# A change to a kernel

A Trainium2 kernel in raw Bass. Each change is traced through the code before it is run; then its result is given, and at the end why.

## The inputs

From the reference program:

~~~python
D_MODEL = 1024
BATCH = 1
SEQ = 256
DEPTH = 2
DEC_BATCH = 8
DEC_SEQ = 8
PAST_LEN = 2048
PAGE_SIZE = 128
D_MIX = D_MODEL
D_A = D_MIX // 2
N_A = 64
H_A = D_A // N_A
D_B = D_MIX - D_A
H_B = 4
DK_B = D_B // H_B
R_W = 64
R_A = 64
R_G = 128
RWKV_COLS = 3 * D_A + R_W + R_A + R_G
MLSTM_COLS = 4 * D_B + 2 * H_B
IN_COLS = RWKV_COLS + MLSTM_COLS
RWKV_SPLITS = [D_A, 2 * D_A, 3 * D_A, 3 * D_A + R_W, 3 * D_A + R_W + R_A]
MLSTM_SPLITS = [2 * D_B, 3 * D_B, 4 * D_B, 4 * D_B + H_B]
CONV_W = 4
CHUNK = 64
D_FF = 2816
ALPHA = (2.0 * DEPTH) ** 0.25
BETA = (8.0 * DEPTH) ** -0.25
LN_EPS = 1e-5
GN_EPS = 64e-5
MH_EPS = 1e-6
kernel_name = 'hymba_rwkv7_mlstm_macaron_deepnorm_step'
~~~

The reference program's inputs, by name, type and shape:

~~~text
x_prompt: float32 [1, 256, 1024]
x_sample: float32 [8, 8, 1024]
state_shift: float32 [2, 8, 1792]
state_wkv: float32 [2, 8, 8, 64, 64]
state_conv: float32 [2, 8, 3, 1024]
state_C: float32 [2, 8, 4, 128, 128]
state_n: float32 [2, 8, 4, 128]
state_m: float32 [2, 8, 4]
ffn1_wg: float32 [2, 1024, 2816]
ffn1_wu: float32 [2, 1024, 2816]
ffn1_wd: float32 [2, 2816, 1024]
ln1_g: float32 [2, 1024]
ln1_b: float32 [2, 1024]
w_in: float32 [2, 1024, 3848]
mu_shift: float32 [2, 1792]
w0: float32 [2, 512]
w2: float32 [2, 64, 512]
a0: float32 [2, 512]
a2: float32 [2, 64, 512]
g2: float32 [2, 128, 512]
k_k: float32 [2, 512]
k_a: float32 [2, 512]
r_k: float32 [2, 8, 64]
gn_g: float32 [2, 512]
gn_b: float32 [2, 512]
conv_w: float32 [2, 4, 1024]
conv_b: float32 [2, 1024]
i_bias: float32 [2, 4]
f_bias: float32 [2, 4]
mh_g: float32 [2, 512]
w_out: float32 [2, 1024, 1024]
ln2_g: float32 [2, 1024]
ln2_b: float32 [2, 1024]
ffn2_wg: float32 [2, 1024, 2816]
ffn2_wu: float32 [2, 1024, 2816]
ffn2_wd: float32 [2, 2816, 1024]
ln3_g: float32 [2, 1024]
ln3_b: float32 [2, 1024]
~~~

## The kernel

This version passes the check below. Parts that the changes do not touch are left out, as marked.

~~~python
import math
from contextlib import ExitStack
import concourse.bass as bass
from concourse import mybir
ALU = mybir.AluOpType
ACT = mybir.ActivationFunctionType
F32 = mybir.dt.float32
F32R = mybir.dt.float32r
AX_X = mybir.AxisListType.X
P = 128
NEG = -1e30
E_HALF = math.exp(-0.5)
class Signal:
    def __init__(self, sem, n, head=0):
        self.sem, self.n, self.head = sem, n, head
    def by(self, L, k):
        return L * self.n + (self.head + k)
def hymba_kernel(nc, I, O):
    DEPTH, DM, FF = I["ffn1_wg"].shape
    TP = I["x_prompt"].shape[1]
    SB, ST, _ = I["x_sample"].shape
    TS = SB * ST
    T = TP + TS
    HA, NA = I["state_wkv"].shape[2:4]
    HB, DK = I["state_C"].shape[2:4]
    CW = I["conv_w"].shape[1]
    DA, DB = HA * NA, HB * DK
    RW = I["w2"].shape[1]
    ALPHA = (2.0 * DEPTH) ** 0.25
    LN_EPS, GN_EPS, MH_EPS = 1e-5, 64e-5, 1e-6
    KSCALE = DK ** -0.5
    KT = DM // P
    NFF = FF // P
# ... lines 34 to 37 left out
    NRW = 3 * NJ + 2
    NQK = 2 * DB // P
    NIN = NQK + 2 * HB + NRW
    TV, TO, TR = NQK, NQK + HB, NQK + 2 * HB
    RCOLS = I["mu_shift"].shape[1]
    GCOL = RCOLS + 4 * DB
    LEAD = CW - 1
    SEG = LEAD + ST
    S0C = LEAD + TP
    W = S0C + SB * SEG
    NTT = 3
    TT = [(0, P), (P, P), (2 * P, TS)]
    assert T == 320 and TP == 2 * P and NA == CH == TS and 2 * NA == P == DK and RW == CH and KT == 8 and ST == 8
# ... lines 51 to 67 stand in the diff
        def sb(name, shape, dt=F32):
            return ctx.enter_context(nc.sbuf_tensor(name, shape, dt))
        def signal(name, n, head=0):
            return Signal(ctx.enter_context(nc.semaphore(name)), n, head)
        raw = sb("raw", [P, RS, KT * P])
        whi = sb("whi", [P, RS, KT * P], F32R)
        wlo = sb("wlo", [P, RS, KT * P], F32R)
        x = sb("x", [P, KT, T])
        with ExitStack() as split:
            xh = split.enter_context(nc.sbuf_tensor("xh", [P, KT, T], F32R))
            xl = split.enter_context(nc.sbuf_tensor("xl", [P, KT, T], F32R))
# ... lines 79 to 102 left out
        with ExitStack() as hidden:
            hh = hidden.enter_context(nc.sbuf_tensor("hh", [P, NFF, T], F32R))
            hl = hidden.enter_context(nc.sbuf_tensor("hl", [P, NFF, T], F32R))
# ... lines 106 to 108 left out
        def area(at, *dims, rows=P, of=scratch):
            n = math.prod(dims)
            assert at + n <= of.shape[1], (at, dims)
# ... lines 112 to 116 left out
        FB = 16000 + RCOLS + 2 * DB
        silu = area(FB, 2, T)
        hval = area(FB + 2 * T, 2, T)
# ... lines 120 to 126 left out
        proj = area(0, NIN, W)
        zflat = z[:, :, :].rearrange("p a b -> p (a b)")
        A0 = NIN * W
# ... lines 130 to 190 left out
        snew = z[:, :, :].rearrange("p a b -> p (a b)")[:, 0:SB * NJ * NA].rearrange(
            "p (b j n) -> p b j n", b=SB, j=NJ)
        s0sum = area(15872, NJ, 2, 2, TS, rows=NA)
        wkv_out = area(0, SB, NJ, 2, NA, rows=NA)
        pwkv_out = area(15872, NJ, 2, NA, rows=NA)
        yr = area(21632, NCH, NJ, NA)
        yc = area(10752, NCH, NJ, NA)
# ... lines 198 to 204 stand in the diff
        ident_ready = signal("ident_ready", 0, 1)
        consts = signal("consts", 0, 1)
        rows_in = signal("rows_in", 0, 16 * NTT)
        x_turned = signal("x_turned", 0, KT)
        x0_ready = signal("x0_ready", 0, KT)
        x0_hi = signal("x0_hi", 0, KT)
        x_ready = signal("x_ready", 3 * KT, KT)
# ... lines 212 to 230 left out
        proj_ready = signal("proj_ready", NIN, RS)
# ... lines 232 to 312 left out
        NSTEP = sum(NLV)
# ... lines 314 to 355 left out
        def seqs(ap):
            s = ap.shape
            names = " ".join(f"q{i}" for i in range(len(s) - 1))
            return ap.rearrange(f"{names} (b t) -> {names} b t", t=ST)
        def hist(ap):
            s = ap.shape
# ... lines 362 to 364 left out
        def bcast(ap, dim, n):
            sh = list(ap.shape)
# ... lines 367 to 395 left out
        def turn(pe, out, src):
            rows = src.shape[0]
            if tuple(src.shape) == (P, P):
                return pe.transpose(out, src, ident[:, :])
            return pe.matmul(out, src, ident[0:rows, 0:rows], start=True, stop=True)
# ... lines 401 to 435 left out
        def tensor_mixers(pe, L):
            pe.wait_ge(proj_ready.sem, proj_ready.by(L, NIN))
            pe.wait_ge(n0_ready.sem, n0_ready.by(L, 1))
            pe.wait_ge(cols_ready.sem, cols_ready.by(L, 1))
            for n in range(NRW):
                src = proj[:, TR + n, S0C - SEG:W].rearrange("p (s t) -> p s t", t=SEG)[:, :, SEG - 1]
                last = pe.transpose(bank[4 + n // 4][0:SB + 1, (n % 4) * P:(n % 4 + 1) * P], src, ident[:, :])
# ... lines 443 to 589 left out
            for c in range(NCH):
# ... lines 591 to 606 left out
                turns = S0_TURNS.get(c, ((), (), ()))
                for b in turns[0]:
# ... lines 609 to 614 left out
                for b in turns[1]:
# ... lines 616 to 634 left out
                for b in turns[2]:
# ... lines 636 to 703 left out
        def copy_ends(act, L):
            act.activation(ends[:, :, :, :], proj[:, 0:NQK, S0C - SEG:W].rearrange(
                "p n (s t) -> p n s t", t=SEG)[:, :, :, SEG - LEAD:SEG], ACT.Copy)
            act.activation(seqs(vs[:, :, :]), hist(proj[:, TV:TO, :])[:, :, :, LEAD:SEG],
                           ACT.Copy).then_inc(ends_ready.sem, 1)
# ... lines 709 to 717 left out
        def copy_ends_out(act, L):
            act.wait_ge(ends_turned.sem, ends_turned.by(L, 1))
            for i in range(2):
                last = act.activation(ctail[:, i * 512:(i + 1) * 512], bank[4 + i][0:LEAD * (SB + 1), :], ACT.Copy)
            last.then_inc(ends_out.sem, 1)
        def copy_keys_values(act, L, n):
            rows = TT[n][1]
            act.wait_ge(kv_turned.sem, kv_turned.by(L, n + 1))
            act.activation(kt[0:rows, n, :, :], bank[4][0:rows, :].rearrange("p (h d) -> p h d", h=HB), ACT.Copy)
            act.activation(va[0:rows, n, :, 0:DK], bank[5][0:rows, :].rearrange("p (h d) -> p h d", h=HB),
                           ACT.Copy).then_inc(kv_ready.sem, 1)
        def copy_gate_columns(act, L):
            act.wait_ge(n0_turned.sem, n0_turned.by(L, 1))
            act.activation(n0[:, :, :], bank[6][:, 0:SB * HB].rearrange("p (b h) -> p b h", b=SB),
                           ACT.Copy).then_inc(n0_ready.sem, 1)
            act.wait_ge(cols_turned.sem, cols_turned.by(L, 1))
            for n in range(NTT):
                rows = TT[n][1]
                src = bank[7][0:rows, n * 4 * HB:(n + 1) * 4 * HB].rearrange("p (q h) -> p q h", q=4)
                act.activation(cols[0:rows, n, 0, :], src[:, 0, :], ACT.Copy)
                last = act.activation(cols[0:rows, n, 1:4, :], src[:, 1:4, :], ACT.Exp)
            last.then_inc(cols_ready.sem, 1)
        def scalar_mixers(act, L):
            act.wait_ge(tail_turned.sem, tail_turned.by(L, 1))
            for i in range(4):
                n = min(512, RCOLS - i * 512)
                last = act.activation(tail[:, i * 512:i * 512 + n], bank[4 + i][0:SB + 1, 0:n], ACT.Copy)
            last.then_inc(tail_ready.sem, 1)
            for n in range(NTT):
# ... lines 747 to 757 left out
                for g in range(2):
                    last = act.activation(num[0:rows, n, 2 * g:2 * g + 2, :], bank[3 + g][0:rows, 0:2 * (DK + 1)]
                                          .rearrange("p (h d) -> p h d", h=2), ACT.Copy)
# ... lines 761 to 772 left out
            act.activation(nrow[:, :], bank[5][0:HB + SB * HB, 0:P], ACT.Copy).then_inc(nrow_ready.sem, 1)
# ... lines 774 to 794 left out
            for j in range(NJ):
                last = act.activation(gg[:, j, :], bank[j][:, 0:T], ACT.Copy)
# ... lines 797 to 807 left out
            for q in range(2):
                part = slice(q * CH, (q + 1) * CH)
                last = act.activation(zv[part, :, :, 1 - q, :], rm[part, 2 * NJ:3 * NJ, :].rearrange(
                    "p j (c t) -> p j c t", t=CH), ACT.Copy)
            last.then_inc(zv_ready.sem, 1)
            act.activation(yb[:, :, :], yb_new[:, :, :], ACT.Copy).then_inc(yb_moved.sem, 1)
            act.wait_ge(ab_ready.sem, ab_ready.by(L, 1))
            act.wait_ge(k_ready.sem, k_ready.by(L, 1))
            for i, (of_v, c) in enumerate(TURNS):
                act.wait_ge(turned.sem, turned.by(L, i + 1))
                act.activation((uv if of_v else bkt)[:, c, :, :, :].rearrange("p j s t -> p (j s t)"),
                               bank[4 + i % 4][:, :], ACT.Copy).then_inc(turned_out.sem, 1)
            for n, (lv, c) in enumerate(LEVELS):
                act.wait_ge(x_mm.sem, x_mm.by(L, n + 1))
                if lv < NLV[c] - 1:
                    last = act.activation(xi[:, c, :, :], bank[2 + n % 2][:, :].rearrange(
                        "p (j s) -> p j s", j=NJ), ACT.Copy)
                if lv:
                    last = act.activation(xti[:, c, :, :], bank[4 + n % 2][:, :].rearrange(
                        "p (j s) -> p j s", j=NJ), ACT.Copy)
                last.then_inc(x_copied.sem, 1)
            for c in range(NCH):
                if c == NPC:
                    act.wait_ge(s0_mm.sem, s0_mm.by(L, 1))
                    for g in range(2):
                        last = act.activation(s0sum[:, 2 * g:2 * g + 2, :, :, :].rearrange("p j q s t -> p (j q s t)"),
                                              bank[6 + g][0:NA, :], ACT.Copy)
                    last.then_inc(s0sum_ready.sem, 1)
                act.wait_ge(r_mm.sem, r_mm.by(L, c + 1))
                act.activation(rsb[:, :, :], bank[0][:, 0:NJ * NA].rearrange("p (j v) -> p j v", j=NJ),
                               ACT.Copy).then_inc(r_ready.sem, 1)
                turns = S0_TURNS.get(c, ((), (), ()))
                for b in turns[0] + turns[1]:
                    act.wait_ge(s0_turned.sem, s0_turned.by(L, b + 1))
                    act.activation(s0[:, b, :, :], bank[4 + b % 2][:, 0:NJ * NA].rearrange("p (j v) -> p j v", j=NJ),
                                   ACT.Copy).then_inc(s0_ready.sem, 1)
                act.wait_ge(y_mm.sem, y_mm.by(L, c + 1))
                act.activation(yr[:, c, :, :], bank[2][:, 0:NJ * NA].rearrange("p (j v) -> p j v", j=NJ),
                               ACT.Copy).then_inc(y_ready.sem, 1)
                for b in turns[2]:
                    act.wait_ge(s0_turned.sem, s0_turned.by(L, b + 1))
                    act.activation(s0[:, b, :, :], bank[4 + b % 2][:, 0:NJ * NA].rearrange("p (j v) -> p j v", j=NJ),
                                   ACT.Copy).then_inc(s0_ready.sem, 1)
# ... lines 851 to 853 left out
            act.activation(xh[:, NJ:KT, :], yb[:, :, :], ACT.Copy).then_inc(mix_hi.sem, 1)
            act.wait_ge(pw_turned.sem, pw_turned.by(L, 1))
            act.activation(pwkv_out[:, :, :, :].rearrange("p j q k -> p (j q k)"), bank[ST_BANKS[0]][0:NA, :],
                           ACT.Copy).then_inc(sw_ready.sem, 1)
            for b in range(SB):
                if b == 3:
                    act.wait_ge(ya_ready.sem, ya_ready.by(L, 1))
                    act.activation(xh[:, 0:NJ, :], ya[:, :, :], ACT.Copy).then_inc(mix_hi.sem, 1)
                act.wait_ge(sw_turned.sem, sw_turned.by(L, b + 1))
                act.activation(wkv_out[:, b, :, :, :].rearrange("p j q k -> p (j q k)"),
                               bank[ST_BANKS[b + 1]][0:NA, :], ACT.Copy).then_inc(sw_ready.sem, 1)
# ... lines 865 to 873 left out
        def gate_sums(dve, L):
# ... lines 875 to 879 left out
            stt(out=row[:, 3, :], in0=row[:, 1, :], scalar=0.0, in1=row[:, 2, :], op0=ALU.min, op1=ALU.subtract)
# ... lines 881 to 883 left out
            tt(row[:, 5, :], row[:, 0, :], row[:, 4, :], ALU.subtract)
# ... lines 885 to 902 left out
            tt(seqs(row[:, 9, TP:T]), per_seq(lim[:, 8:8 + SB]), seqs(m_[:, TP:T]), ALU.subtract)
            stt(out=row[:, 10, :], in0=b_, scalar=-1.0, in1=m_, op0=ALU.mult, op1=ALU.subtract)
            for at in (0, P):
                ts(row[:, 11, at:at + P], g_[:, at:at + P], m_[:, at + P - 1:at + P], None, ALU.subtract)
            tt(seqs(row[:, 11, TP:T]), seqs(g_[:, TP:T]), per_seq(m_[:, TP + ST - 1:T:ST]),
               ALU.subtract).then_inc(rows_ready.sem, 1)
# ... lines 909 to 921 left out
        def vector_mixers(dve, L):
# ... lines 923 to 987 left out
            tt(heads(hc), heads(hc), wide(1), ALU.subtract)
# ... lines 989 to 1020 left out
            cur = proj[:, TR:NIN, :]
# ... lines 1022 to 1058 left out
            tt(e2[:, :, :], cum[:, :, :], lw[:, :, :], ALU.subtract).then_inc(cumx_ready.sem, 1)
# ... lines 1060 to 1137 left out
            tt(hd(yc), hd(yr), st(0), ALU.subtract)
# ... lines 1139 to 1155 left out
            tt(xl[:, NJ:KT, :], yb[:, :, :], xh[:, NJ:KT, :].bitcast(F32), ALU.subtract)
# ... lines 1157 to 1166 left out
            tt(xl[:, 0:NJ, :], ya[:, :, :], xh[:, 0:NJ, :].bitcast(F32), ALU.subtract).then_inc(mix_ready.sem, 1)
        def make_constants(pool):
# ... lines 1169 to 1175 left out
            sel_(out=ident[:, :], in_=ident[:, :], compare_op=ALU.not_equal, fill=1.0, base=0, pattern=[[-1, P]],
# ... lines 1177 to 1182 left out
            for q in range(2):
                part = slice(q * CH, (q + 1) * CH)
                ms(headones[part, part], 1.0)
                for kind in range(2):
                    for incl in range(2):
                        m = scmask[part, kind, incl, :]
                        sel_(out=m, in_=m, compare_op=ALU.is_ge, fill=0.0, base=incl - 1, pattern=[[1, CH]],
# ... lines 1190 to 1195 left out
                sel_(out=bm, in_=bm, compare_op=ALU.is_ge, fill=0.0, base=0, pattern=[[-ST, SB]],
                     channel_multiplier=1)
            for q in range(2):
                part = slice(q * CH, (q + 1) * CH)
                bm = bmask[part, :]
                sel_(out=bm, in_=bm, compare_op=ALU.is_ge, fill=0.0, base=ST - 1, pattern=[[ST, SB]],
                     channel_multiplier=-1)
                for incl in range(2):
                    m = seqs(scmask[part, 1, incl, :])
                    sel_(out=m, in_=m, compare_op=ALU.is_ge, fill=0.0, base=0, pattern=[[-ST, SB], [0, ST]],
                         channel_multiplier=1)
                for lv in range(6):
# ... lines 1208 to 1210 left out
                    sel_(out=m, in_=m, compare_op=ALU.is_ge, fill=0.0, base=-b if lv else 0,
                         pattern=[[-2 * b, n], [0, b]], channel_multiplier=1)
            m = negmask[:, 0, :]
            sel_(out=m, in_=m, compare_op=ALU.is_ge, fill=NEG, base=0, pattern=[[1, P]], channel_multiplier=-1)
            m = negmask[0:TS, 1, 0:TS]
            sel_(out=m, in_=m, compare_op=ALU.is_ge, fill=NEG, base=0, pattern=[[1, TS]], channel_multiplier=-1)
            for h in range(HB):
                m = sel[:, h, :]
                sel_(out=m, in_=m, compare_op=ALU.is_equal, fill=0.0, base=-h, pattern=[[0, P]],
# ... lines 1220 to 1225 left out
            for q in range(2):
                part = slice(q * CH, (q + 1) * CH)
                for lv in range(6):
                    b = 1 << lv
                    m = lvmask[part, lv, :].rearrange("p (g s t) -> p g s t", s=2, t=b)[:, :, int(lv == 0), :]
                    sel_(out=m, in_=m, compare_op=ALU.is_ge, fill=0.0, base=2 * b - 1 if lv else 0,
                         pattern=[[2 * b, CH // (2 * b)], [0, b]], channel_multiplier=-1)
            m = seqs(negmask[0:TS, 1, 0:TS])
            sel_(out=m, in_=m, compare_op=ALU.is_ge, fill=NEG, base=0, pattern=[[-ST, SB], [0, ST]],
                 channel_multiplier=1)
            for q in range(2):
                part = slice(q * CH, (q + 1) * CH)
                for lv in range(6):
                    m = lvmask[part, lv, :]
                    sel_(out=m, in_=m, compare_op=ALU.not_equal, fill=1.0, base=0, pattern=[[-1, CH]],
                         channel_multiplier=1)
            pool.nop().then_inc(consts.sem, 1)
        def start_layer(pool, L):
            at = 0
            lay = lambda w: w[bass.ds(L, 1)]
            for name, n in (("mu_shift", NRW), ("w0", NJ), ("a0", NJ), ("k_k", NJ), ("k_a", NJ), ("r_k", NJ),
                            ("gn_g", NJ), ("gn_b", NJ), ("mh_g", NJ), ("conv_b", NQK), ("conv_w", CW * NQK)):
                w = lay(I[name])
                if name == "r_k":
                    src = w.rearrange("l (j h) n -> (l j) (h n)", h=2)
                elif name == "conv_w":
                    src = w.rearrange("l c (n p) -> (l c n) p", p=P)
                else:
                    src = w.rearrange("l (n p) -> (l n) p", p=P)
                pool.dma_start(vrow1[at:at + n, :], src).then_inc(vrows_in.sem, 16)
# ... lines 1256 to 1264 left out
        def pool_mixers(pool, L):
# ... lines 1266 to 1274 left out
            for q, at in enumerate((0, 32)):
                src = lay(I["w_in"])[:, :, GCOL + q * HB:GCOL + (q + 1) * HB].rearrange(
                    "l (k p) n -> p (l k) n", p=P)
                dma(gatew[:, :, at:at + HB], src).then_inc(gatew_in.sem, 16)
# ... lines 1279 to 1376 left out
            for b in range(SB):
                last = pool.tensor_tensor(s0[:, b, :, :], s0[:, b, :, :],
                                          bcast(dlast[:, :, NPC + b:NPC + b + 1], 2, NA), ALU.mult)
            last.then_inc(s0_decayed.sem, 1)
            pool.wait_ge(sw_ready.sem, sw_ready.by(L, SB + 1))
            carry(pool)
            dma(lay(O["p_wkv"]).rearrange("l b h v k -> v (l b h) k"),
# ... lines 1384 to 1391 stand in the diff
                        body(first + u, i)
            else:
                for u in range(RS * turns):
                    body(first + u, 0)
            for u in range(RS * turns, count):
                body(first + u, 0)
        LN_SUMS = [(bank[4], bank[5]), (bank[0], bank[1]), (bank[4], bank[5])]
        WO_BANKS = (5, 6, 7, 4)
        GROUP = (4, KT - 1, 4)
        @block.sync
        def _(sp):
            tok = [I["x_prompt"][0, 0:P, :], I["x_prompt"][0, P:2 * P, :],
# ... lines 1404 to 1414 stand in the diff
                    def up(p, i):
# ... lines 1416 to 1422 stand in the diff
                            src = wd[bass.ds(L, 1), bass.ds((i * RS + (p - first)) * 2 * P, 2 * P),
                                     half * 4 * P:(half + 1) * 4 * P]
                            load(p, i, src.rearrange("l (k p) n -> p (l k) n", p=P))
                        each(sp, first, NDN, down)
                ffn(U1, I["ffn1_wg"], I["ffn1_wu"], I["ffn1_wd"])
                each(sp, WI, TR, lambda p, i: load(p, i, columns(I["w_in"], (i * RS + (p - WI)) * P + RCOLS)))
                each(sp, WI + TR, NRW, lambda p, i: load(p, i, columns(I["w_in"], (i * RS + (p - WI - TR)) * P)))
                each(sp, WO, KT, lambda p, i: load(p, i, columns(I["w_out"], (i * RS + (p - WO)) * P)))
                ffn(U2, I["ffn2_wg"], I["ffn2_wu"], I["ffn2_wd"])
            for n, (at, rows) in enumerate(TT):
                sp.wait_ge(end_low.sem, n + 1)
                sp.wait_ge(end_high.sem, n + 1)
                dst = (O["y_prompt"][0, at:at + rows, :] if n < 2 else O["y_sample"].rearrange("b t d -> (b t) d"))
                sp.dma_start(dst, xrows[0:rows, n, :]).then_inc(y_out.sem, 16)
            sp.wait_ge(y_out.sem, 16 * NTT)
        def three_passes(pe, out, slot, at, hi, lo, start, stop):
            w_hi, w_lo = whi[:, slot, at:at + P], wlo[:, slot, at:at + P]
            pe.matmul(out, w_hi, hi, start=start, stop=False)
            pe.matmul(out, w_hi, lo, start=False, stop=False)
            return pe.matmul(out, w_lo, hi, start=False, stop=stop)
        @block.tensor
        def _(pe):
            pe.wait_ge(ident_ready.sem, 1)
            pe.wait_ge(rows_in.sem, 16 * NTT)
            for k in range(KT):
                for n, (at, rows) in enumerate(TT):
# ... lines 1449 to 1467 stand in the diff
                def ln_sums_of_group(which):
                    pe.wait_ge(group_ready.sem, group_ready.by(L, which + 1))
                    for out, src in zip(LN_SUMS[which], (zsum, sqsum)):
                        pe.matmul(out[:, 0:T], ones[:, :], src, start=True, stop=False)
                def ln_sums(which):
                    sums = LN_SUMS[which]
                    for o in range(GROUP[which], KT):
# ... lines 1475 to 1479 left out
                def ffn(base, f, which):
                    def up(p, i):
                        d = p - base
                        if d % 2 == 0:
                            pe.wait_ge(up_done.sem, up_done.by(L, f * NFF + (RS // 2) * i + d // 2 - 1))
                        chunk_of_columns(p, i, bank[d % RS][:, 0:T])
                    pe.wait_ge(up_done.sem, up_done.by(L, f * NFF))
                    first_chunks(base, 2 * f, [bank[n][:, 0:T] for n in range(LOOK)])
                    up(base + LOOK, 0)
                    each(pe, base + RS, NUP - RS, up)
                    if f == 0:
                        pe.wait_ge(vrows_in.sem, vrows_in.by(L, 16 * 17))
                        pe.transpose(bank[7][:, 0:NV1], vrow1[0:NV1, :], ident[0:NV1, 0:NV1])
                        pe.transpose(bank[7][:, NV1:NV1 + NV2], vrow2[0:NV2, :],
                                     ident[0:NV2, 0:NV2]).then_inc(vec_turned.sem, 1)
                        pe.wait_ge(vec_ready.sem, vec_ready.by(L, 1))
                    for half in range(2):
                        first = base + NUP + half * NDN
                        banks = [bank[4 * (1 - half) + o][:, 0:T] for o in range(4)]
                        if half:
                            pe.wait_ge(up_done.sem, up_done.by(L, (f + 1) * NFF))
                        def down(p, i, c=None):
                            pe.wait_ge(lo_ready.sem, lo_ready.by(L, RS * i + p + 1))
                            if half == 0:
                                pe.wait_ge(hl_done.sem, hl_done.by(L, f * NFF + 2 * RS * i + 2 * (p - first) + 2))
                            for k2 in range(2):
                                k = 2 * RS * i + 2 * (p - first) + k2
                                for o in range(4):
# ... lines 1508 to 1516 stand in the diff
                            pe.wait_ge(consts.sem, 1)
                            ln_sums_of_group(which)
                        down(first + 2 * RS + 1, 0)
                        down(first + 2 * RS + 2, 0)
                    ln_sums(which)
                ffn(U1, 0, 0)
                pe.wait_ge(hist_in.sem, hist_in.by(L, 32))
# ... lines 1524 to 1528 left out
                def in_tile(p, i):
                    pe.wait_ge(proj_ready.sem, proj_ready.by(L, RS * i + (p - WI) - RS + 1))
                    chunk_of_columns(p, i, bank[(p - WI) % RS][:, 0:T])
                pe.wait_ge(proj_ready.sem, proj_ready.by(L, 0))
                first_chunks(WI, 1, [bank[n][:, 0:T] for n in range(LOOK)])
                in_tile(WI + LOOK, 0)
                each(pe, WI + RS, TR - RS, in_tile)
                for t in range(TR, NIN):
# ... lines 1537 to 1544 left out
                    in_tile(WI + t, 0)
                tensor_mixers(pe, L)
                pe.wait_ge(mix_ready.sem, mix_ready.by(L, 1))
                for p in range(WO, WO + KT):
                    if p == WO:
                        pe.wait_ge(sw_ready.sem, sw_ready.by(L, 4))
                    if p == WO + 3:
                        pe.wait_ge(sw_ready.sem, sw_ready.by(L, SB + 1))
                    if p - WO >= 4:
                        pe.wait_ge(z_ready.sem, z_ready.by(L, KT + p - WO - 3))
                    chunk_of_columns(p, 0, bank[WO_BANKS[(p - WO) % 4]][:, 0:T])
                ln_sums_of_group(1)
                ln_sums(1)
                ffn(U2, 1, 2)
            pe.wait_ge(x_ready.sem, KT + DEPTH * 3 * KT)
            for n, (at, rows) in enumerate(TT):
                for half in range(2):
                    for k in range(4):
                        last = pe.transpose(bank[2 * n + half][0:rows, k * P:(k + 1) * P],
                                            x[:, 4 * half + k, at:at + rows], ident[:, :])
                    last.then_inc(end_turned.sem, 1)
        @block.scalar
        def _(act):
# ... lines 1568 to 1579 stand in the diff
                        act.activation(sq[:, o, :], z[:, o, :], ACT.Square).then_inc(sq_ready.sem, 1)
                def layer_norm(which):
                    act.activation(early, sq[0:1, 0, 0:1], ACT.Ln)
                    act.wait_ge(var_ready.sem, var_ready.by(L, which + 1))
                    act.activation(rstd, var, ACT.Ln)
                    act.drain()
                    act.activation(rstd, rstd, ACT.Exp, scale=-0.5).then_inc(rstd_ready.sem, 1)
                    g0 = V_LN + which * 2 * KT
                    for o in range(KT):
                        act.wait_ge(norm_ready.sem, norm_ready.by(L, which * KT + o + 1))
                        g, b = vec[:, g0 + o:g0 + o + 1], vec[:, g0 + KT + o:g0 + KT + o + 1]
                        act.activation(xh[:, o, :], z[:, o, :], ACT.Identity, scale=g, bias=b).then_inc(
                            xh_ready.sem, 1)
                def ffn(base, f, which, follow):
                    def up(p, i):
                        split_hi(p + LOOK, i)
                        d = p - base
                        if d % 2:
                            pair = (RS // 2) * i + d // 2
                            act.wait_ge(used.sem, used.by(L, RS * i + p))
                            act.wait_ge(up_done.sem, up_done.by(L, f * NFF + pair - 1))
                            act.activation(silu[:, (d // 2) % 2, :], bank[d - 1][:, 0:T], ACT.Silu).then_inc(
                                silu_ready.sem, 1)
                    each(act, base, NUP, up)
                    if f == 0:
                        act.wait_ge(vec_turned.sem, vec_turned.by(L, 1))
                        act.activation(vec[:, :], bank[7][:, 0:NV1 + NV2], ACT.Copy).then_inc(vec_ready.sem, 1)
                    each(act, base + NUP + LOOK, NDN, split_hi)
                    squares(0, 4, which)
                    each(act, base + NUP + NDN + LOOK, NDN - LOOK, split_hi)
                    for p in follow:
# ... lines 1611 to 1618 stand in the diff
                               bank[6][:, 0:NRW * SB].rearrange("p (n b) -> p n b", b=SB), ACT.Copy)
                act.activation(hist(proj[:, 0:NQK, :])[:, :, :, 0:LEAD],
                               bank[7][:, 0:NQK * 24].rearrange("p (n b j) -> p n b j", b=SB, j=LEAD),
                               ACT.Copy).then_inc(hist_ready.sem, 1)
                def in_tile(p, i):
                    act.wait_ge(used.sem, used.by(L, RS * i + p + 1))
                    n = RS * i + (p - WI)
                    for dst, src in ((slice(LEAD, LEAD + TP), bank[(p - WI) % RS][:, 0:TP]),
                                     (None, bank[(p - WI) % RS][:, TP:T])):
# ... lines 1628 to 1631 left out
                        if dst:
                            act.activation(tile[:, :, dst].rearrange("p k t -> p (k t)"), src, ACT.Copy)
                        else:
                            out = tile[:, :, S0C:W].rearrange("p k (b t) -> p (k b) t", t=SEG)[:, :, LEAD:SEG]
                            act.activation(out, src.rearrange("p (b t) -> p b t", t=ST), ACT.Copy).then_inc(
                                proj_ready.sem, 1)
                def in_step(p, i):
                    split_hi(p + LOOK, i)
                    in_tile(p, i)
                each(act, WI, TR, in_step)
                for t in range(TR, NIN):
                    split_hi(WI + t + LOOK if t + LOOK < NIN else WO + t + LOOK - NIN)
                    in_tile(WI + t, 0)
# ... lines 1645 to 1650 left out
                    if t == TR + 2:
                        act.wait_ge(conv_ready.sem, conv_ready.by(L, NQK))
                        act.activation(qk[:, :, :], qk[:, :, :], ACT.Silu).then_inc(qk_ready.sem, 1)
                    if t == TR + 3:
                        copy_ends_out(act, L)
                    if t in (TR + 4, TR + 6, TR + 8):
                        copy_keys_values(act, L, (t - TR - 4) // 2)
                    if t == TR + 10:
                        copy_gate_columns(act, L)
                scalar_mixers(act, L)
                for p in range(WO, WO + KT):
# ... lines 1662 to 1668 stand in the diff
                    end_high.sem, 1)
        @block.vector
        def _(dve):
            dve.nop().then_inc(up_done.sem, 2)
            dve.nop().then_inc(proj_ready.sem, RS)
            dve.nop().then_inc(hl_done.sem, 2)
            for k in range(KT):
                dve.wait_ge(x_turned.sem, k + 1)
                dve.tensor_copy(x[:, k, :], bank[k][:, 0:T]).then_inc(x0_ready.sem, 1)
            for k in range(KT):
# ... lines 1679 to 1689 stand in the diff
                        dve.scalar_tensor_tensor(out=z[:, o, :], in0=bank[b0 + (o - first) % 4][:, 0:T], scalar=c,
                                                 in1=x[:, o, :], op0=ALU.mult, op1=ALU.add).then_inc(
                            z_ready.sem, 1)
                def layer_norm(which):
                    dve.wait_ge(stats_ready.sem, stats_ready.by(L, which + 1))
                    dve.tensor_scalar(mean, LN_SUMS[which][0][:, 0:T], 1.0 / DM, None, ALU.mult)
                    dve.drain()
                    dve.tensor_tensor(rstd, mean, mean, ALU.mult)
                    dve.drain()
                    dve.scalar_tensor_tensor(out=var, in0=LN_SUMS[which][1][:, 0:T], scalar=1.0 / DM, in1=rstd,
                                             op0=ALU.mult, op1=ALU.subtract)
# ... lines 1701 to 1703 left out
                    dve.tensor_tensor(z[:, 0:4, :], z[:, 0:4, :],
                                      bcast(mean.rearrange("p (k t) -> p k t", k=1), 1, 4), ALU.subtract)
# ... lines 1706 to 1708 left out
                    for o in range(KT):
                        g, b = vec[:, g0 + o:g0 + o + 1], vec[:, g0 + KT + o:g0 + KT + o + 1]
                        dve.tensor_tensor(z[:, o, :], z[:, o, :], rstd, ALU.mult).then_inc(norm_ready.sem, 1)
                        if o + 4 < KT:
                            dve.tensor_tensor(z[:, o + 4, :], z[:, o + 4, :], mean, ALU.subtract)
                        dve.drain()
                        dve.tensor_scalar(x[:, o, :], z[:, o, :], g, b, ALU.mult, ALU.add).then_inc(xf_ready.sem, 1)
                def ffn(base, f, which, follow):
                    def up(p, i):
                        split_lo(p + LOOK, i)
                        d = p - base
                        if d % 2:
                            s = (d // 2) % 2
                            pair = f * NFF + (RS // 2) * i + d // 2
                            dve.wait_ge(used.sem, used.by(L, RS * i + p + 1))
                            dve.wait_ge(silu_ready.sem, silu_ready.by(L, pair + 1))
                            dve.wait_ge(hl_done.sem, hl_done.by(L, pair - 1))
                            if f == 1 and d == 1:
                                dve.wait_ge(wkv_left.sem, wkv_left.by(L, 32))
                            k = (RS // 2) * i + d // 2
                            out = (hh[:, k, :] if isinstance(i, int) else
                                   hh[:, bass.ds(k, 1), :].rearrange("p k t -> p (k t)"))
                            dve.tensor_tensor(out, silu[:, s, :], bank[d][:, 0:T], ALU.mult)
                            dve.tensor_tensor(hval[:, s, :], silu[:, s, :], bank[d][:, 0:T], ALU.mult).then_inc(
                                up_done.sem, 1)
                    each(dve, base, NUP, up)
                    c = 0.5 / ALPHA
                    each(dve, base + NUP + LOOK, NDN, split_lo)
                    residual(0, 4, which, c, 4, lambda o: base + NUP + NDN)
                    each(dve, base + NUP + NDN + LOOK, NDN - LOOK, split_lo)
                    for p in follow:
# ... lines 1740 to 1747 stand in the diff
                    split_lo(WI + LOOK + NQK + n)
                    conv(dve, L, n)
                for t in range(TR, NIN):
                    split_lo(WI + t + LOOK if t + LOOK < NIN else WO + t + LOOK - NIN)
                    if t == TR:
                        dve.memset(va[:, :, :, DK:DK + 1], 1.0)
                        dve.tensor_scalar(omu, vec[:, V_MU:V_MU + NRW], -1.0, 1.0, ALU.mult, ALU.add)
                    if t == TR + 1:
                        gate_rows(dve, L)
                    if t == TR + 2:
                        gate_sums(dve, L)
                    if t == TR + 11:
                        weighted_keys(dve, L)
                vector_mixers(dve, L)
                for p in range(WO, WO + KT):
# ... lines 1763 to 1769 stand in the diff
        @block.gpsimd
# ... lines 1771 to 1777 stand in the diff
                        pair = f * NFF + k + 2 * i
                        pool.wait_ge(up_done.sem, up_done.by(L, pair + 1))
                        at = lambda t: (t[:, bass.ds(k + 2 * i, 1), :].rearrange("p k t -> p (k t)"))
                        pool.tensor_tensor(at(hl), hval[:, k % 2, :], at(hh).bitcast(F32), ALU.subtract).then_inc(
                            hl_done.sem, 1)
                    with pool.Fori(0, NFF // 2) as i:
                        one(0, i)
                        one(1, i)
                def group_sums(which):
                    for o in range(1, GROUP[which]):
                        for done, out, src in ((z_ready, zsum, z), (sq_ready, sqsum, sq)):
# ... lines 1789 to 1791 left out
                            last = pool.tensor_tensor(out, src[:, 0, :] if o == 1 else out, src[:, o, :], ALU.add)
                    last.then_inc(group_ready.sem, 1)
                def x_lo(which):
                    for o in range(KT):
                        pool.wait_ge(xh_ready.sem, xh_ready.by(L, which * KT + o + 1))
                        pool.wait_ge(xf_ready.sem, xf_ready.by(L, which * KT + o + 1))
                        pool.tensor_tensor(xl[:, o, :], x[:, o, :], xh[:, o, :].bitcast(F32), ALU.subtract).then_inc(
# ... lines 1799 to 1816 left out
def kernel(**inputs):
# ... lines 1818 to 1821 left out
    arrays, ins, outs = {}, {}, {}
    for name in _INS:
        a = _np.ascontiguousarray(inputs[name])
        arrays[f"in_{name}"] = a
        ins[name] = nc.dram_tensor(f"in_{name}", a.shape, mybir.dt.from_np(a.dtype), kind="ExternalInput").ap()
    for name, like in _OUTS:
        shape = list(inputs[like].shape)
        if name.startswith("p_"):
            shape[1] = inputs["x_prompt"].shape[0]
        outs[name] = nc.dram_tensor(f"out_{name}", shape, F32, kind="ExternalOutput").ap()
    hymba_kernel(nc, ins, outs)
    r = _run(nc, [arrays], core_ids=[0])
    return tuple(r.results[0][f"out_{name}"] for name, _ in _OUTS)
~~~

## The check

Each version is built for the chip and then run in the instruction-level simulator with its race detector on. The run must end, and the outputs must be finite and agree with the reference within bounds. A version can fail by a data race, a semaphore race, a deadlock, NaN or inf, wrong values, a read of memory that it has not written, or a refusal by the build. The simulator fills memory that was never written with NaN and refuses most reads of bytes that still belong to an earlier tile.

## Change 1, to the kernel above

~~~diff
--- before.py
+++ after.py
@@ -51,17 +51,11 @@
     RS = 4
     NUP, NDN = 2 * NFF, NFF // 2
     FFN = NUP + 2 * NDN
-    up4 = lambda n: -(-n // RS) * RS
     U1 = 0
-    WI = up4(FFN)
-    WO = WI + up4(NIN)
+    WI = U1 + FFN
+    WO = WI + NIN
     U2 = WO + KT
-    NPOS = U2 + up4(FFN)
-    PADS = [(U1 + FFN, WI), (WI + NIN, WO), (U2 + FFN, NPOS)]
-    REAL = [p for p in range(NPOS) if not any(a <= p < b for a, b in PADS)]
-    steps_of = {p: 1 + sum(b - a for a, b in PADS if a == p + 1) for p in REAL}
-    loads_before = {p: sum(q % RS == p % RS and q < p for q in REAL) for p in REAL}
-    slot_loads = [sum(p % RS == s for p in REAL) for s in range(RS)]
+    NPOS = U2 + FFN
     LOOK = 3
     assert NUP % RS == 0 and NDN == 2 * RS + 3 and NIN == 7 * RS + 2
     with ExitStack() as ctx:
@@ -198,7 +192,7 @@
         ysq = area(12032, NCH, NJ, NA)
         ya = area(13312, NJ, T)
         bank = [ctx.enter_context(nc.psum_tensor(f"bank{i}", [P, 512], F32)) for i in range(8)]
-        raw_in = [signal(f"raw_in{s}", 16 * slot_loads[s]) for s in range(RS)]
+        raw_in = [signal(f"raw_in{s}", 0) for s in range(RS)]
         hi_ready = signal("hi_ready", NPOS)
         lo_ready = signal("lo_ready", NPOS)
         used = signal("used", NPOS)
@@ -1384,8 +1378,10 @@
                 pwkv_out[:, :, :, :].rearrange("v j q k -> v (j q) k")).then_inc(wkv_left.sem, 16)
             dma(lay(O["s_wkv"]).rearrange("l b h v k -> v (l b h) k"),
                 wkv_out[:, :, :, :, :].rearrange("v b j q k -> v (b j q) k")).then_inc(wkv_left.sem, 16)
+        def slot_of(L, p):
+            return (L * NPOS + p) % RS
         def each(eng, first, count, body):
-            turns = (count - (steps_of[first + count - 1] > 1)) // RS
+            turns = count // RS
             if turns > 1:
                 with eng.Fori(0, turns) as i:
                     for u in range(RS):
@@ -1404,11 +1400,13 @@
                    I["x_sample"].rearrange("b t d -> (b t) d")]
             for n, (_, rows) in enumerate(TT):
                 sp.dma_start(xrows[0:rows, n, :], tok[n]).then_inc(rows_in.sem, 16)
-            with sp.Fori(0, DEPTH) as L:
+            for L in range(DEPTH):
                 def load(p, i, src):
-                    dst = raw[:, p % RS, :].rearrange("p (k n) -> p k n", n=src.shape[-1])
-                    sp.wait_ge(lo_ready.sem, lo_ready.by(L, RS * i + max(0, p - RS + 1)))
-                    sp.dma_start(dst, src).then_inc(raw_in[p % RS].sem, 16)
+                    slot = slot_of(L, p)
+                    dst = raw[:, slot, :].rearrange("p (k n) -> p k n", n=src.shape[-1])
+                    if L or p >= RS:
+                        sp.wait_ge(lo_ready.sem, lo_ready.by(L, RS * i + p - RS + 1))
+                    sp.dma_start(dst, src).then_inc(raw_in[slot].sem, 16)
                 def columns(w, col, n=P):
                     return w[bass.ds(L, 1), :, bass.ds(col, n)].rearrange("l (k p) n -> p (l k) n", p=P)
                 def ffn(base, wg, wu, wd):
@@ -1416,7 +1414,9 @@
                         d = p - base
                         src = columns(wg if d % 2 == 0 else wu, (i * (RS // 2) + d // 2) * P)
                         load(p, i, src)
-                    each(sp, base, NUP, up)
+                    for p in range(base, base + RS):
+                        up(p, 0)
+                    each(sp, base + RS, NUP - RS, up)
                     for half in range(2):
                         first = base + NUP + half * NDN
                         def down(p, i):
@@ -1449,19 +1449,19 @@
                     last = pe.transpose(bank[k][:, at:at + rows], xrows[0:rows, n, k * P:(k + 1) * P],
                                         ident[0:rows, 0:rows])
                 last.then_inc(x_turned.sem, 1)
-            with pe.Fori(0, DEPTH) as L:
+            for L in range(DEPTH):
                 def chunk_of_columns(p, i, out):
                     pe.wait_ge(lo_ready.sem, lo_ready.by(L, RS * i + p + 1))
                     for k in range(KT):
-                        last = three_passes(pe, out, p % RS, k * P, xh[:, k, :], xl[:, k, :], k == 0, k == KT - 1)
-                    last.then_inc(used.sem, steps_of[p])
+                        last = three_passes(pe, out, slot_of(L, p), k * P, xh[:, k, :], xl[:, k, :], k == 0, k == KT - 1)
+                    last.then_inc(used.sem, 1)
                 def first_chunks(base, which, outs):
                     for n in range(LOOK):
                         pe.wait_ge(lo_ready.sem, lo_ready.by(L, base + n + 1))
                     for k in range(KT):
                         pe.wait_ge(x_ready.sem, x_ready.by(L, KT * (which - 1) + k + 1))
                         for n in range(LOOK):
-                            last = three_passes(pe, outs[n], (base + n) % RS, k * P, xh[:, k, :], xl[:, k, :],
+                            last = three_passes(pe, outs[n], slot_of(L, base + n), k * P, xh[:, k, :], xl[:, k, :],
                                                 k == 0, k == KT - 1)
                             if k == KT - 1:
                                 last.then_inc(used.sem, 1)
@@ -1508,9 +1508,9 @@
                                     hid = lambda t: (t[:, k, :] if isinstance(i, int) else
                                                      t[:, bass.ds(k, 1), :].rearrange("p k t -> p (k t)"))
                                     last = three_passes(
-                                        pe, banks[o], p % RS, (4 * k2 + o) * P, hid(hh), hid(hl),
+                                        pe, banks[o], slot_of(L, p), (4 * k2 + o) * P, hid(hh), hid(hl),
                                         p == first and k2 == 0, p == first + NDN - 1 and k2 == 1)
-                            last.then_inc(used.sem, steps_of[p])
+                            last.then_inc(used.sem, 1)
                         down(first, 0)
                         each(pe, first + 1, 2 * RS, down)
                         if half:
@@ -1568,12 +1568,13 @@
             for k in range(KT):
                 act.wait_ge(x0_ready.sem, k + 1)
                 act.activation(xh[:, k, :], x[:, k, :], ACT.Copy).then_inc(x0_hi.sem, 1)
-            with act.Fori(0, DEPTH) as L:
+            for L in range(DEPTH):
                 def split_hi(p, i=0):
-                    act.wait_ge(raw_in[p % RS].sem, raw_in[p % RS].by(L, 16 * (i + loads_before[p] + 1)))
-                    act.wait_ge(used.sem, used.by(L, RS * i + max(0, p - RS + 1)))
-                    act.activation(whi[:, p % RS, :], raw[:, p % RS, :], ACT.Copy).then_inc(
-                        hi_ready.sem, steps_of[p])
+                    slot = slot_of(L, p)
+                    act.wait_ge(raw_in[slot].sem, 16 * (i + (L * NPOS + p) // RS + 1))
+                    if L or p >= RS:
+                        act.wait_ge(used.sem, used.by(L, RS * i + p - RS + 1))
+                    act.activation(whi[:, slot, :], raw[:, slot, :], ACT.Copy).then_inc(hi_ready.sem, 1)
                 def squares(first, last, which):
                     for o in range(first, last):
                         act.wait_ge(z_ready.sem, z_ready.by(L, which * KT + o + 1))
@@ -1611,8 +1612,9 @@
                         split_hi(p)
                     squares(4, KT, which)
                     layer_norm(which)
-                for p in range(LOOK):
-                    split_hi(p)
+                if L == 0:
+                    for p in range(LOOK):
+                        split_hi(p)
                 ffn(U1, 0, 0, range(WI, WI + LOOK))
                 act.wait_ge(hist_turned.sem, hist_turned.by(L, 1))
                 act.activation(hist(proj[:, TR:NIN, :])[:, :, :, LEAD - 1],
@@ -1662,7 +1664,7 @@
                     split_hi(p + LOOK)
                     squares(p - WO, p - WO + 1, 1)
                 layer_norm(1)
-                ffn(U2, 1, 2, [])
+                ffn(U2, 1, 2, range(NPOS, NPOS + LOOK) if L + 1 < DEPTH else [])
             for n, (_, rows) in enumerate(TT):
                 act.wait_ge(end_turned.sem, 2 * n + 2)
                 act.activation(xrows[0:rows, n, 4 * P:8 * P], bank[2 * n + 1][0:rows, :], ACT.Copy).then_inc(
@@ -1679,11 +1681,12 @@
                 dve.wait_ge(x0_hi.sem, k + 1)
                 dve.tensor_tensor(xl[:, k, :], x[:, k, :], xh[:, k, :].bitcast(F32), ALU.subtract).then_inc(
                     x_ready.sem, 1)
-            with dve.Fori(0, DEPTH) as L:
+            for L in range(DEPTH):
                 def split_lo(p, i=0):
+                    slot = slot_of(L, p)
                     dve.wait_ge(hi_ready.sem, hi_ready.by(L, RS * i + p + 1))
-                    dve.tensor_tensor(wlo[:, p % RS, :], raw[:, p % RS, :], whi[:, p % RS, :].bitcast(F32),
-                                      ALU.subtract).then_inc(lo_ready.sem, steps_of[p])
+                    dve.tensor_tensor(wlo[:, slot, :], raw[:, slot, :], whi[:, slot, :].bitcast(F32),
+                                      ALU.subtract).then_inc(lo_ready.sem, 1)
                 def residual(first, last, which, c, b0, done):
                     for o in range(first, last):
                         dve.wait_ge(used.sem, used.by(L, done(o)))
@@ -1740,8 +1743,9 @@
                         split_lo(p)
                     residual(4, KT, which, c, 0, lambda o: base + FFN)
                     layer_norm(which)
-                for p in range(LOOK):
-                    split_lo(p)
+                if L == 0:
+                    for p in range(LOOK):
+                        split_lo(p)
                 ffn(U1, 0, 0, range(WI, WI + LOOK))
                 each(dve, WI + LOOK, NQK, split_lo)
                 for n in range(NQK):
@@ -1763,7 +1767,7 @@
                     split_lo(p + LOOK)
                     residual(p - WO, p - WO + 1, 1, 1.0 / ALPHA, WO_BANKS[(p - WO) % 4], lambda o: WO + o + 1)
                 layer_norm(1)
-                ffn(U2, 1, 2, [])
+                ffn(U2, 1, 2, range(NPOS, NPOS + LOOK) if L + 1 < DEPTH else [])
             for n, (_, rows) in enumerate(TT):
                 dve.wait_ge(end_turned.sem, 2 * n + 1)
                 dve.tensor_copy(xrows[0:rows, n, 0:4 * P], bank[2 * n][0:rows, :]).then_inc(end_low.sem, 1)
@@ -1771,7 +1775,7 @@
         def _(pool):
             make_constants(pool)
             pool.wait_ge(x_turned.sem, KT)
-            with pool.Fori(0, DEPTH) as L:
+            for L in range(DEPTH):
                 start_layer(pool, L)
                 def hidden_lo(f):
                     def one(k, i):
~~~

### Trace

1. The diff in order.
   - Constants: `up4`, `PADS`, `REAL`, `steps_of`, `loads_before` and `slot_loads` go. `WI`, `WO`, `U2` and `NPOS` become unpadded sums.
   - `raw_in[s]` gets `n = 0`.
   - `slot_of(L, p)` is new; `each` uses `count // RS`.
   - sync: `Fori` over L becomes a Python loop. `load` uses `slot_of` and a conditional wait on `lo_ready`. The first RS up-loads are peeled.
   - tensor: Python L, slots through `slot_of`, `used` rises by 1.
   - scalar: Python L. `split_hi` has a new `raw_in` target and a conditional `used` wait, and writes `whi`. The LOOK prologue runs only at L = 0, and follow positions are added after U2.
   - vector: Python L; `split_lo` writes `wlo` with slots through `slot_of`, and `lo_ready` rises by 1; the prologue and the follow positions change in the same way.
   - gpsimd: Python L only.

2. Position numbers. KT = 8, NFF = 22, NUP = 44, NDN = 11, FFN = 66. NIN = 8 + 8 + 14 = 30. So U1 = 0, WI = 66, WO = 96, U2 = 104, NPOS = 170. Before, they were 68, 100, 108 and 176. As 170 % 4 = 2, layer 1 position 0 falls in slot 2. `slot_of(1, 0)` gives 170 % 4 = 2, and `slot_of(0, 170)`, used by the follow of layer 0, gives 2 as well. L is now a Python int, so the slot is static. A loop trip adds RS*i = 4i, which leaves it unchanged. Slot agreement holds on all four engines.

3. Does any total of `hi_ready`, `lo_ready` or `used` drift from `L*170 + k`? Each position gives +1 on each. The prologue covers 0..2 in layer 0, and the loops go on to 169. The follow of layer 0 covers 170..172, which replaces the prologue of layer 1. In layer 1 the follow is empty, and the sums end at 340. The totals match.

4. `raw_in`: the wait is `16 * (i + (L * NPOS + p) // RS + 1)`. Global position g is load number g//4 + 1 of its slot. For g = 0 the target is 16, for g = 7 it is 32, for g = 170 it is 16*43 = 688, and for g = 339 it is 1360. The next load into a slot waits for `lo_ready` of the previous occupant, which follows the wait on the earlier `raw_in`. So two DMAs never fill one count together. This closes the concern the Trainium skill raises in its DMA page about two transfers in flight sharing a semaphore.

5. `load`: `if L or p >= RS` decides from the static p, while i runs. Could a trip i > 0 lose its wait in layer 0? The sync code issues `for p in range(base, base + RS): up(p, 0)` outside any loop, then `each(sp, base + RS, NUP - RS, up)`. There p = 4..7, so the wait is emitted: at p = 4, i = 0 it is 1, and at p = 7, i = 9 it is 36 + 4 = 40. In layer 1, p = 0 waits for 170 - 3 = 167. The peel closes this side, and addresses follow `i * (RS // 2) + d // 2` with d = 4..7, giving columns 2..21.

6. `each`: for 44 there are 11 trips; for 11 there are 2 trips and a tail of 3 at first+8..first+10; for 16 there are 4; for 8 there are 2. Tails pass i = 0 with the full p, so their counts stay right.

7. `split_hi` has the same static condition: `if L or p >= RS: act.wait_ge(used.sem, used.by(L, RS * i + p - RS + 1))`. Its callers in layer 0 are the prologue with p = 0..2, i = 0, where nothing earlier uses the slot. The next is `each(act, base, NUP, up)` with base = 0, whose first line is `split_hi(p + LOOK, i)`. No trip is peeled here. The loop bodies have p = 0, 1, 2, 3, so split positions are 3, 4, 5, 6. For 3 the condition is false, so the wait is left out of the loop body for every i from 0 to 10.

8. Trip i = 1: this body converts g = 7 and writes `whi[:, 3, :]`. Its former occupant is g = 3, read by the matmuls of chunk 3. The needed bound is `used` ≥ 4. The removed form asked for `RS * i + max(0, p - RS + 1)` = 4 + 0 = 4, so this bound was present before.

9. Does another wait on the scalar queue give `used` ≥ 4 before it? In trip 0, body p = 3 runs `split_hi(6, 0)` with a wait of 6 - 3 = 3. Then it waits `used.by(L, RS * i + p)` = 3 for the silu of pair 1, which reads bank 2. The `up_done` wait there names pair - 1 = 0, plus the head value; the vector engine starts it with a nop of 2, so at most it tells of earlier pairs. None reaches 4. The silu waits only for the gate chunk 2, while chunk 3 is still to come.

10. Does the data arrival close it? `split_hi(3, 1)` waits for `raw_in[3]` ≥ 16*(1 + 0 + 1) = 32, the load of g = 7. That load waits `lo_ready` ≥ 7 - 3 = 4, so `split_lo` of g = 3 is done. That split comes in the vector body p = 0 of trip 0, before any chunk-3 matmul can run, since `chunk_of_columns(3, 0, ...)` itself waits `lo_ready` ≥ 4. So both the load of g = 7 and chunk 3 are released by one event, and nothing orders the load after the chunk.

11. Middle and last trips. At i = 5, g = 23 overwrites slot 3, last used by g = 19, needing `used` ≥ 20. Trip 4 gave 16 + 3 = 19. At i = 10, g = 43 needs 40, and trip 9 gave 39. Each is short by exactly one, so the last chunk using slot 3 may be reading while ScalarE writes `whi` slot 3.

12. The vector side: `split_lo(3, i)` follows body p = 3 of trip i - 1, which waits `used.by(L, RS * i + p + 1)` = 4(i-1) + 4 = 4i. So `wlo` slot 3 is safe; only `whi` is open. In layer 1 the condition is true through L, and at U2 p ≥ 104, so the gap is confined to the first up phase of layer 0.

13. Layer boundary: `split_hi(170)` at L = 0 waits `used` ≥ 167 and `raw_in[2]` ≥ 688. Layer 1's load of p = 0 waits `lo_ready` ≥ 167. These come from splits and chunks queued earlier, and the vector residual's wait of 170 needs only positions up to 169. No wait cycle appears. The omitted lines 1537-1544 and 1645-1650 cannot add a wait inside the faulty loop.

14. Weighing: counts, slots, loads and the layer hand-over close. The missing `used` wait for split position 3 in the scalar loop leaves a ScalarE write to `whi[:, 3, :]` unordered with TensorE reads of the previous chunk from trip 1 on. The engines are ordered only by semaphores, as the Trainium skill's architecture page says. Wrong values could follow on some schedules, but the unordered access is met first, at g = 7. The forecast is a data race.

Verdict before the run: it fails with a data race (chance of passing: 4 in 100).

### Result

The version failed with a data race.

~~~text
RaceCondition: Single-core race (core 0)
WRITE(whi) without proper synchronization with prior op READ(whi) which is PE instruction #98, but this WRITE is only synchronized with PE instructions through #96.
Prior Instruction I-1293 :  PE Matmult out=[dt.float32@bank3_set:[[512, 128], [1, 320]]] in=[dt.float32r@xl_set:[[2560, 128], [1, 320]], dt.float32r@whi_set+3072:[[4096, 128], [1, 128]]] start_tensor_calc=False stop_tensor_calc=False tile_size=(128, 128) tile_position=(0, 0) 
Current Instruction I-8356 : ACT Activation wait:S[raw_in3]>=R[Activation_tmp_8353] out=[dt.float32r@whi_set+3072:[[4096, 128], [1, 1024]]] in=[dt.float32@raw_set+3072:[[4096, 128], [1, 1024]], 0, 1, 0] func=ActivationFunctionType.Copy  update:S[hi_ready]++1
~~~

## Trying a fix

Steps 7 to 11 found it. The first 96 PE instructions are 24 transposes and the 72 matmuls of `first_chunks`. #98 is the second matmul of chunk 3, reading `whi+3072`, slot 3, into `bank3`. The ACT write, waiting on `raw_in3`, is `split_hi(3, i)` without its `used` wait.

~~~diff
--- before.py
+++ after.py
@@ -1573,6 +1573,6 @@
                     slot = slot_of(L, p)
                     act.wait_ge(raw_in[slot].sem, 16 * (i + (L * NPOS + p) // RS + 1))
-                    if L or p >= RS:
-                        act.wait_ge(used.sem, used.by(L, RS * i + p - RS + 1))
+                    if L or p >= RS - 1:
+                        act.wait_ge(used.sem, used.by(L, RS * i + (p - RS + 1)))
                     act.activation(whi[:, slot, :], raw[:, slot, :], ACT.Copy).then_inc(hi_ready.sem, 1)
                 def squares(first, last, which):
~~~

Position 3 now waits for `used` at 4i in every trip: 0 at first, then 4 before `whi` slot 3 is rewritten. The chunks behind that count need only earlier splits, so no cycle arises. Positions 0 to 2 run once in layer 0 and need no wait. Slots and totals are unchanged. The remaining risk is a second race that this one hid, at the layer hand-over or in a left-out line. Chance of passing: 84 in 100.

The patched version passed the check.

The run confirms that the restored `used` wait closes the race and that no second fault shows; the patched version was not run on a chip. It cures the fault at the overlap the kernel had before the change, giving up nothing of the change. The brackets alter no value. The forecast's "need only earlier splits" is false: `first_chunks` also waits for `x_ready`, and `up` for `up_done`. Earlier work supplies both, so no cycle arises.

## Why change 1 failed

The rule that decides the case is in the code and the message: a slot may be overwritten only after its last reader. The removed line kept it by waiting unconditionally for `RS * i + max(0, p - RS + 1)`. The new condition tests the static `p`, while `i` is a run-time value, so the one test settled every trip. The Trainium skill's architecture page calls unsynchronised access to the same memory a real hazard, so a chip is exposed too (not run).

The trace in hindsight. The forecast of a data race was right. Step 7 decided it, by seeing that `p` is static while `i` runs and that ScalarE's loop has no peeled trip. Steps 8 to 10 then found the needed bound missing. The result bears out step 9's answer that no other wait covered chunk 3. The patched version passed with `split_lo` and the sync loads untouched, which agrees with steps 5 and 12, and with no cycle at the layer boundary, as step 13 expected.

To carry over. When a wait is made conditional at build time on a static position inside a run-time loop, check the condition for every trip on each engine. Either the trips that the condition is meant to exempt are peeled, or the condition must keep the wait for every position in a loop body whose overwrite no other wait orders in every trip.
